# A change to a kernel

A Trainium2 kernel in Tile. Each change is traced through the code before it is run; then its result is given, and at the end why.

## The inputs

From the reference program:

~~~python
D_MODEL = 1024
BATCH = 1
SEQ = 1024
DEPTH = 1
D_MIX = D_MODEL
HEAD_DIM = 64
D_ATTN = D_MIX // 2
D_CONV = D_MIX - D_ATTN
N_HEADS = D_ATTN // HEAD_DIM
N_KV_HEADS = 2
GQA_GROUP = N_HEADS // N_KV_HEADS
D_KV = N_KV_HEADS * HEAD_DIM
WINDOW = 128
BLOCK = WINDOW
CONV_WIDTH = 31
N_BUCKETS = 32
MAX_DISTANCE = 128
D_FF = 2816
FFN_CONV_WIDTH = 3
LN_EPS = 1e-5
DEEPNORM_ALPHA = (2.0 * DEPTH) ** 0.25
DEEPNORM_BETA = (8.0 * DEPTH) ** -0.25
Q_END = D_ATTN
K_END = Q_END + D_KV
V_END = K_END + D_KV
A_END = V_END + D_CONV
D_IN = A_END + D_CONV
kernel_name = "hybrid_swa_sink_conformer_convffn_deepnorm"
_first_inputs = setup_inputs
_narrow_inputs = setup_inputs
~~~

The reference program's inputs, by name, type and shape:

~~~text
x: float32 [1, 1024, 1024]
w_in: float32 [1, 1024, 1792]
b_in: float32 [1, 1792]
attn_sinks: float32 [1, 8]
rel_bias_table: float32 [32, 8]
conv_dw_w: float32 [1, 31, 512]
conv_dw_b: float32 [1, 512]
conv_ln_g: float32 [1, 512]
conv_ln_b: float32 [1, 512]
attn_out_gain: float32 [1, 512]
conv_out_gain: float32 [1, 512]
w_out: float32 [1, 1024, 1024]
b_out: float32 [1, 1024]
ln1_g: float32 [1, 1024]
ln1_b: float32 [1, 1024]
w_up: float32 [1, 1024, 5632]
ffn_dw_w: float32 [1, 3, 5632]
ffn_dw_b: float32 [1, 5632]
w_down: float32 [1, 2816, 1024]
ln2_g: float32 [1, 1024]
ln2_b: float32 [1, 1024]
~~~

## The kernel

This version passes the check below.

~~~python
from contextlib import ExitStack
import math
import numpy as np
import concourse.bass as bass
import concourse.tile as tile
from concourse import mybir
from concourse._compat import with_exitstack
F32 = mybir.dt.float32
F32R = mybir.dt.float32r
AF = mybir.ActivationFunctionType
ALU = mybir.AluOpType
P = 128
S = 1024
D = 1024
KT = D // P
NH = 8
HD = 64
DA = 512
W = 128
NB = S // W
HALF = 512
TB = HALF // P
KW = 31
DFF = 2816
NC = DFF // P
NBUCKET = 32
EPS = 1e-5
ALPHA = 2.0 ** 0.25
NEG = -1e30
LINE = 384
GROUP = 2
ALONE = 6
SCRIPT = ('0hx00j0hxixxiiiacaaaaaaaaaaaaannnaaagaggqqgaaaqkqoAAAoAAAAAo'
          'ACAoAAllAANAAAANAlAlfNfAOOOfOffLLLLsffffsss')
SKEW = (1, 2, 5)
KOFF = (4, 5)
AHEAD = 1
LNM = (0, 0, 1, 1)
XM = (1, 1)
PT = {'x0': 'AT', 'x1': 'AS', 'glu0': 'AS', 'glu1': 'A', 'kv0': 'A', 'kv1': 'A', 'q0': 'AN', 'q1': 'A', 'v0': 'T', 'v1': 'T',
      'tail': 'T', 'out0': 'A', 'out1': 'A', 'ln0': 'A', 'ln1': 'A', 'up0': 'AY', 'up1': 'AY', 'down0': 'SNY', 'down1': 'S'}
PS = {'A': 2, 'S': 2, 'T': 2, 'Y': 1, 'N': 1}
UNIT = 512
BASE = 384
D0 = 74
LANES = {
    'raw': [D0, D0 + 2, D0 + 4], 'wh': [D0 + i for i in range(6, 12)], 'wl': [D0 + i for i in range(12, 17)],
    'z': [D0 + i for i in (17, 18, 19)], 'cy': [D0 + i for i in range(20, 28)], 'p': [D0 + i for i in range(28, 32)],
    'hank': [D0 + i for i in range(28, 32)], 'bias': [D0 + i for i in range(32, 36)], 'sq': [D0 + 36],
    'nsum': [8, 9], 'nz': [10], 'nsq': [48, 49, 50, 51], 'ph': [52, 54],
    'bo': [D0 + 20], 'g1': [D0 + 22], 'b1': [D0 + 20],
    'oh': [16, 17, 18, 19, 20, 21], 'ol': [22, 23, 24, 25, 26, 27], 'or': [28, 30],
    'gh': [40, 41, 42, 43], 'gl': [44, 45, 46, 47],
}
LANES_NORM1 = {'nsum': [68, 69], 'nz': [70], 'nsq': [64, 65, 66, 67]}
LANES_OUT1 = {'bo': [32], 'oh': [48, 49, 50, 51, 52], 'ol': [53, 54, 55, 38, 39], 'or': [34, 36]}
LANES_FFN = {'gh': [D0 + i for i in range(28, 32)], 'gl': [D0 + i for i in range(24, 28)]}
LANES_JOINT = {'z': [D0 + i for i in (17, 18, 19, 36)],
               'ts': [D0 + i for i in (32, 33, 34)], 'u': [D0 + i for i in (20, 21, 22, 23, 35)]}
FREE = [i for a in (0, 1, 2, 3, 5) for i in range(8 * a, 8 * a + 8)]
LANES_END = {'g2': [D0 + 32], 'b2': [D0 + 34], 'gh': FREE[0:6], 'gl': FREE[6:12], 'dh': FREE[12:24], 'dl': FREE[24:36]}
@with_exitstack
def hybrid_layer_kernel(
    ctx: ExitStack,
    tc: tile.TileContext,
    x, w_in, b_in, attn_sinks, rel_bias_table, conv_dw_w, conv_dw_b,
    conv_ln_g, conv_ln_b, attn_out_gain, conv_out_gain, w_out, b_out,
    ln1_g, ln1_b, w_up, ffn_dw_w, ffn_dw_b, w_down, ln2_g, ln2_b,
    c_mats, c_line, out,
):
    nc = tc.nc
    ps = ctx.enter_context(tc.tile_pool(name="ps", bufs=4, space=bass.MemoryType.PSUM))
    dr = ctx.enter_context(tc.tile_pool(name="dr", bufs=1, space=bass.MemoryType.DRAM))
    lanes = {k: list(v) for k, v in LANES.items()}
    turn = {}
    placed = {}
    def at(byte, shape, dt=F32, tag="t"):
        key = (byte, tuple(shape), dt)
        if key not in placed:
            placed[key] = nc.alloc_sbuf_tensor_at(f"{tag}_{len(placed)}", list(shape), dt, offset=BASE + byte)[:]
        return placed[key]
    def sbt(shape, tag, dt=F32):
        lane = lanes[tag]
        k = turn.get(tag, 0) % len(lane)
        turn[tag] = k + 1
        return at(lane[k] * 4 * UNIT, shape, dt, tag)
    def psA(shape=(P, 512)):
        return ps.tile(list(shape), F32, name="psA", tag="A", bufs=PS["A"])
    def psB(shape=(P, 512), tag="T"):
        return ps.tile(list(shape), F32, name="ps" + tag, tag=tag, bufs=PS[tag])
    ps_turn = {}
    def psk(key, shape=(P, 512)):
        tags = PT[key]
        k = ps_turn[key] = ps_turn.get(key, -1) + 1
        return psB(shape, tags[k % len(tags)])
    def f(ap):
        return ap.bitcast(F32)
    order = mybir.DependencyInfo(mybir.DependencyClass.NoSync, mybir.DependencyReason.DATA)
    last_load = [None]
    last_bulk = [None]
    def chain(first, last):
        if last_bulk[0] is not None:
            tc.add_manual_dep(first.ins, last_bulk[0].ins.name, order, reason="matrix products keep their order")
        last_bulk[0] = last
    last_tap = [None]
    def tap(i):
        if last_tap[0] is not None:
            tc.add_manual_dep(i.ins, last_tap[0].ins.name, order, reason="one convolution tap at a time")
        last_tap[0] = i
    def load(dst, src):
        i = nc.sync.dma_start(out=dst, in_=src).ins
        if last_load[0] is not None:
            tc.add_manual_dep(i, last_load[0].name, order, reason="loads keep their order")
        last_load[0] = i
    tiny = at(111 * 4 * UNIT, [P, 408], F32, "tiny")
    rings, top = {}, [0]
    def ring(tag, w, n):
        if tag not in rings:
            rings[tag] = [top[0], 0, n]
            top[0] += w * n
        r = rings[tag]
        o = r[0] + r[1] % r[2] * w
        r[1] += 1
        return tiny[:, o:o + w]
    HC = 4 * (KW - 1 + HALF)
    def hconv_area(H):
        return at((56 + 8 * H) * 4 * UNIT, [P, 4, KW - 1 + HALF], F32, "hconv")
    def early(o, n, parts=P):
        return at(56 * 4 * UNIT + 4 * (HC + o), [P, n], F32, "early")[0:parts, :]
    const = at(72 * 4 * UNIT, [P, 8 * P], F32, "const")
    ident = const[:, 0:P]
    nc.scalar.dma_start(out=ident, in_=c_mats[0])
    ones = const[:, P:2 * P]
    nc.vector.memset(ones, 1.0 / 512.0)
    ones1 = const[:, 2 * P:3 * P]
    nc.vector.memset(ones1, 1.0)
    par = const[:, 3 * P:6 * P].rearrange("p (i c) -> p i c", c=P)
    carry = const[:, 6 * P:6 * P + 4 * NC].rearrange("p (u t) -> p u t", t=2)
    small = const[:, 6 * P + 4 * NC:]
    mhalf = small[:, 0:4]
    nc.vector.memset(mhalf, -0.5)
    bq8 = small[:, 4:8]
    sink = small[:, 8:16]
    nsink = small[:, 16:24]
    flip = early(0, P)
    nc.scalar.dma_start(out=flip, in_=c_mats[1])
    def r128(ap):
        return ap.rearrange("(r c) -> r c", c=P)
    pr1 = early(1 * P, P)
    pr2 = early(2 * P, P)
    pr3 = early(3 * P, P)
    nc.vector.memset(pr1, 0.0)
    nc.vector.memset(pr2, 0.0)
    nc.vector.memset(pr3, 0.0)
    def head_rows(dst, src):
        for g in range(2):
            nc.scalar.dma_start(
                out=dst[:, g * HD:(g + 1) * HD],
                in_=src[g * 256:(g + 1) * 256].rearrange("(i d) -> i d", d=HD))
    head_rows(pr1[0:4, :], b_in[0:512])
    nc.scalar.dma_start(out=pr1[4:14, :], in_=r128(b_in[512:1792]))
    nc.scalar.dma_start(out=pr1[14:18, :], in_=r128(conv_dw_b))
    nc.scalar.dma_start(out=pr2[0:124, :], in_=conv_dw_w.rearrange("k (r c) -> (k r) c", c=P))
    nc.scalar.dma_start(out=pr1[18:22, :], in_=r128(conv_ln_g))
    nc.scalar.dma_start(out=pr1[22:26, :], in_=r128(conv_ln_b))
    head_rows(pr1[26:30, :], attn_out_gain)
    nc.scalar.dma_start(out=pr1[30:34, :], in_=r128(conv_out_gain))
    nc.scalar.dma_start(out=pr1[34:78, :], in_=r128(ffn_dw_b))
    nc.scalar.dma_start(out=pr1[78:122, :], in_=r128(ffn_dw_w[2]))
    nc.scalar.dma_start(out=pr3[0:88, :], in_=ffn_dw_w[0:2].rearrange("k (r c) -> (k r) c", c=P))
    def parameters():
        tp = psB()
        for i, pr in enumerate((pr1, pr2, pr3)):
            nc.tensor.transpose(out=tp[:, i * P:(i + 1) * P], in_=pr, identity=ident)
        nc.vector.tensor_copy(out=par, in_=tp[:, 0:3 * P].rearrange("p (i c) -> p i c", c=P))
        nc.vector.tensor_scalar(out=bq8, in0=par[:, 0, 0:4], scalar1=0.125, scalar2=None, op0=ALU.mult)
    def pcol(t, i):
        return par[:, t, i:i + 1]
    bk, bv = pcol(0, 4), pcol(0, 5)
    ba = [pcol(0, 6 + i) for i in range(4)]
    bg = [pcol(0, 10 + i) for i in range(4)]
    cdb = [pcol(0, 14 + i) for i in range(4)]
    clg = [pcol(0, 18 + i) for i in range(4)]
    clb = [pcol(0, 22 + i) for i in range(4)]
    gain = [pcol(0, 26 + i) for i in range(8)]
    fdb = [pcol(0, 34 + i) for i in range(2 * NC)]
    fw = [[pcol(2, i) for i in range(2 * NC)], [pcol(2, 44 + i) for i in range(2 * NC)],
          [pcol(0, 78 + i) for i in range(2 * NC)]]
    def cdw(k, c):
        return pcol(1, k * 4 + c)
    def split_part(part, tags=("wh", "wl")):
        n, m = part.shape[1], part.shape[2]
        h = sbt([P, n, m], tags[0], F32R)
        nc.scalar.copy(out=h, in_=part)
        l = sbt([P, n, m], tags[1], F32R)
        nc.gpsimd.tensor_tensor(out=l, in0=part, in1=f(h), op=ALU.subtract)
        return [h[:, j, :] for j in range(n)], [l[:, j, :] for j in range(n)]
    def split_weights(src_dma, shape=(P, KT, P), tags=("wh", "wl", "raw")):
        raw = sbt(list(shape), tags[2])
        for dst, src in src_dma(raw):
            load(dst, src)
        n = shape[1]
        hs, ls = [], []
        for k in range(2):
            h, l = split_part(raw[:, k * n // 2:(k + 1) * n // 2, :], tags)
            hs += h
            ls += l
        return hs, ls
    def cols(w, c0):
        wv = w.rearrange("(kt p) m -> p kt m", p=P)
        return lambda raw: [(raw, wv[:, :, c0:c0 + P])]
    def qcols(i):
        def g(raw):
            r = []
            for k in range(2):
                c0 = k * 256 + i * HD
                r.append((raw[:, :, k * HD:(k + 1) * HD],
                          w_in.rearrange("(kt p) m -> p kt m", p=P)[:, :, c0:c0 + HD]))
            return r
        return g
    def mm3(o, wh, wl, xh, xl):
        m = []
        for kt in range(KT):
            m.append(nc.tensor.matmul(out=o, lhsT=wh[kt], rhs=xh[kt], start=kt == 0, stop=False))
            m.append(nc.tensor.matmul(out=o, lhsT=wh[kt], rhs=xl[kt], start=False, stop=False))
        for kt in range(KT):
            m.append(nc.tensor.matmul(out=o, lhsT=wl[kt], rhs=xh[kt], start=False, stop=kt == KT - 1))
        chain(m[0], m[-1])
    def transpose_split(src, xh, xl, t, key):
        for q in range(2):
            b = psk(key)
            for k in range(4):
                kt = q * 4 + k
                nc.tensor.transpose(out=b[:, k * P:(k + 1) * P], in_=src[:, kt * P:(kt + 1) * P], identity=ident)
            bv_ = b.rearrange("p (k t) -> p k t", t=P)
            hd = xh[q][:, :, t * P:(t + 1) * P]
            nc.scalar.copy(out=hd, in_=bv_)
            nc.vector.tensor_tensor(out=xl[q][:, :, t * P:(t + 1) * P], in0=bv_, in1=f(hd), op=ALU.subtract)
    def bcast_row(v, tag):
        t = sbt([P, D], tag)
        load(t, v.partition_broadcast(P))
        return t
    def rsqrt_eps(out_, in_, n, tag="rv"):
        v = ring(tag, 4, 4)
        nc.vector.tensor_scalar(out=v[:, 0:n], in0=in_, scalar1=EPS, scalar2=None, op0=ALU.add)
        nc.gpsimd.tensor_tensor(out=out_, in0=v[:, 0:n], in1=mhalf[:, 0:n], op=ALU.pow)
    def row_stats(r):
        st = ring("st", 12, 2).rearrange("p (a b) -> p a b", a=2)
        for i in range(2):
            nc.vector.bn_stats(out=st[:, i, :], in_=r[:, i * 512:(i + 1) * 512])
        mv = ring("mv", 2, 2)
        nc.vector.bn_aggr(out=mv, in_=st.rearrange("p a b -> p (a b)"))
        rstd = ring("rstd", 1, 2)
        rsqrt_eps(rstd, mv[:, 1:2], 1)
        return mv, rstd
    def layer_norm_rows(r, g, b, H):
        mv, rstd = row_stats(r)
        if LNM[H]:
            nc.vector.scalar_tensor_tensor(out=r, in0=r, scalar=mv[:, 0:1], in1=g, op0=ALU.subtract, op1=ALU.mult)
            nc.vector.scalar_tensor_tensor(out=r, in0=r, scalar=rstd, in1=b, op0=ALU.mult, op1=ALU.add)
        else:
            nc.vector.tensor_scalar(out=r, in0=r, scalar1=mv[:, 0:1], scalar2=rstd, op0=ALU.subtract, op1=ALU.mult)
            nc.gpsimd.tensor_tensor(out=r, in0=r, in1=g, op=ALU.mult)
            nc.vector.tensor_tensor(out=r, in0=r, in1=b, op=ALU.add)
    xT = {}
    qT = {}
    vp = {}
    hconv = {}
    yA, yC, sA, sC = {}, {}, {}, {}
    x1T = {}
    acc = {}
    def area(i):
        return at(i * 4 * 4 * UNIT, [P, 4, HALF], F32R, "x")
    def pair(i):
        return area(2 * i), area(2 * i + 1)
    kt_ = at(36 * 4 * UNIT, [P, 2, S], F32R, "kh")
    kh, kl = kt_[:, 0, :], kt_[:, 1, :]
    def load_x(H):
        (h0, l0), (h1, l1) = pair(2 * H), pair(2 * H + 1)
        xT[H] = ((h0, h1), (l0, l1))
        for t in range(TB):
            xr = sbt([P, D], "raw")
            r0 = (H * TB + t) * P
            load(xr, x[r0:r0 + P, :])
            transpose_split(xr, (h0, h1), (l0, l1), t, "x%d" % H)
            yield
    def glu(H, c):
        xh, xl = [[x_[kt // 4][:, kt % 4, :] for kt in range(KT)] for x_ in xT[H]]
        wa = split_weights(cols(w_in, 768 + c * P))
        pa = psk("glu%d" % H)
        mm3(pa, *wa, xh, xl)
        wg = split_weights(cols(w_in, 1280 + c * P))
        pg = psk("glu%d" % H)
        mm3(pg, *wg, xh, xl)
        sg = sbt([P, HALF], "z")
        nc.scalar.activation(out=sg, in_=pg, func=AF.Sigmoid, bias=bg[c], scale=1.0)
        hc = hconv_area(H)[:, c, :]
        hconv[H, c] = hc
        if H == 0:
            nc.vector.memset(hc[:, 0:KW - 1], 0.0)
        else:
            nc.vector.tensor_copy(out=hc[:, 0:KW - 1], in_=hconv[0, c][:, HALF:HALF + KW - 1])
        nc.vector.scalar_tensor_tensor(out=hc[:, KW - 1:], in0=pa, scalar=ba[c], in1=sg, op0=ALU.add, op1=ALU.mult)
    def proj_kv(H):
        xh, xl = [[x_[kt // 4][:, kt % 4, :] for kt in range(KT)] for x_ in xT[H]]
        w = split_weights(cols(w_in, 512))
        p = psk("kv%d" % H)
        mm3(p, *w, xh, xl)
        kf = sbt([P, HALF], "z")
        nc.scalar.activation(out=kf, in_=p, func=AF.Identity, bias=bk, scale=1.0)
        sl = slice(H * HALF, (H + 1) * HALF)
        nc.scalar.copy(out=kh[:, sl], in_=kf)
        nc.gpsimd.tensor_tensor(out=kl[:, sl], in0=kf, in1=f(kh[:, sl]), op=ALU.subtract)
        w = split_weights(cols(w_in, 640))
        p = psk("kv%d" % H)
        mm3(p, *w, xh, xl)
        vf = sbt([P, HALF], "z")
        nc.scalar.activation(out=vf, in_=p, func=AF.Identity, bias=bv, scale=1.0)
        b = psk("v%d" % H)
        for t in range(TB):
            nc.tensor.transpose(out=b[:, t * P:(t + 1) * P], in_=vf[:, t * P:(t + 1) * P], identity=ident)
        vp_ = []
        for t in range(TB):
            v = at(((32 if H == 0 else 48) + t) * 4 * UNIT, [P, 2, 2, P], F32R, "vpad")
            nc.gpsimd.memset(f(v), 0.0)
            for g in range(2):
                cs = slice(g * HD, (g + 1) * HD)
                src = b[:, t * P + g * HD:t * P + (g + 1) * HD]
                nc.scalar.copy(out=v[:, 0, g, cs], in_=src)
                nc.vector.tensor_tensor(out=v[:, 1, g, cs], in0=src, in1=f(v[:, 0, g, cs]), op=ALU.subtract)
            vp_.append(v)
        vp[H] = vp_
    def proj_q(H):
        xh, xl = [[x_[kt // 4][:, kt % 4, :] for kt in range(KT)] for x_ in xT[H]]
        qh, ql = pair(5 if H == 0 else 0)
        qT[H] = (qh, ql)
        for i in range(4):
            w = split_weights(qcols(i))
            p = psk("q%d" % H)
            mm3(p, *w, xh, xl)
            qf = sbt([P, HALF], "z")
            nc.scalar.activation(out=qf, in_=p, func=AF.Identity, bias=bq8[:, i:i + 1], scale=0.125)
            nc.scalar.copy(out=qh[:, i, :], in_=qf)
            nc.gpsimd.tensor_tensor(out=ql[:, i, :], in0=qf, in1=f(qh[:, i, :]), op=ALU.subtract)
            yield
    def conv_pair(H, c0, dst):
        KO = KOFF[H]
        extra = {}
        for i, c in enumerate((c0, c0 + 1)):
            for k in range(KO):
                slot = 2 * i if k == 0 else 1
                prod = at(64 * 4 * UNIT + 4 * (HC + slot * HALF), [P, HALF], F32, "cp")
                nc.scalar.mul(out=prod, in_=hconv[H, c][:, k:k + HALF], mul=cdw(k, c))
                if k == 0:
                    extra[c] = prod
                else:
                    nc.gpsimd.tensor_tensor(out=extra[c], in0=extra[c], in1=prod, op=ALU.add)
        for k in range(KW - 1, KO - 1, -1):
            for c in (c0, c0 + 1):
                src = hconv[H, c][:, k:k + HALF]
                if k == KW - 1:
                    tap(nc.vector.tensor_scalar(out=dst[c], in0=src, scalar1=cdw(k, c), scalar2=cdb[c],
                                                op0=ALU.mult, op1=ALU.add))
                else:
                    tap(nc.vector.scalar_tensor_tensor(out=dst[c], in0=src, scalar=cdw(k, c), in1=dst[c],
                                                       op0=ALU.mult, op1=ALU.add))
            if k % 8 == 0:
                yield
        for c in (c0, c0 + 1):
            nc.gpsimd.tensor_tensor(out=dst[c], in0=dst[c], in1=extra[c], op=ALU.add)
    def conv(H):
        y = [sbt([P, HALF], "cy") for c in range(4)]
        for c0 in (0, 2):
            yield from conv_pair(H, c0, y)
        cyt[H] = y
    def conv_norm(H):
        y = cyt[H]
        mean = psB(tag="N")
        sums = [sbt([P, HALF], "nsum") for _ in range(2)]
        for i in range(2):
            nc.gpsimd.tensor_tensor(out=sums[i], in0=y[2 * i], in1=y[2 * i + 1], op=ALU.add)
        nc.gpsimd.tensor_tensor(out=sums[0], in0=sums[0], in1=sums[1], op=ALU.add)
        nc.tensor.matmul(out=mean, lhsT=ones, rhs=sums[0], start=True, stop=True)
        var = psB((P, 4), "N")
        sqs = []
        for c in range(4):
            nc.vector.tensor_tensor(out=y[c], in0=y[c], in1=mean, op=ALU.subtract)
            sq = sbt([P, HALF], "nsq")
            nc.scalar.square(out=sq, in_=y[c])
            sqs.append(sq)
        yield
        for t in range(TB):
            for c in range(4):
                nc.tensor.matmul(out=var[:, t:t + 1], lhsT=sqs[c][:, t * P:(t + 1) * P], rhs=ones[:, 0:1],
                                 start=c == 0, stop=c == 3)
        rstd = ring("crstd", 4, 2)
        rsqrt_eps(rstd, var, 4, "nrv")
        dg = sbt([P, TB, P], "nz")
        for t in range(TB):
            nc.vector.tensor_scalar(out=dg[:, t, :], in0=ident, scalar1=rstd[:, t:t + 1], scalar2=None, op0=ALU.mult)
        rb = psB(tag="N")
        nc.tensor.matmul(out=rb, lhsT=ones1, rhs=dg, start=True, stop=True)
        yield
        yh, yl = [[a[:, c, :] for c in range(4)] for a in pair(1)]
        sqs = []
        for c in range(4):
            nc.vector.tensor_tensor(out=y[c], in0=y[c], in1=rb, op=ALU.mult)
            nc.scalar.activation(out=y[c], in_=y[c], func=AF.Silu, bias=clb[c], scale=clg[c])
            nc.scalar.mul(out=yh[c], in_=y[c], mul=gain[4 + c])
            nc.vector.scalar_tensor_tensor(out=yl[c], in0=y[c], scalar=gain[4 + c], in1=f(yh[c]),
                                           op0=ALU.mult, op1=ALU.subtract)
            sq = sbt([P, HALF], "nsq")
            nc.scalar.square(out=sq, in_=y[c])
            sqs.append(sq)
        ms = psB((P, 4), "N")
        for t in range(TB):
            for c in range(4):
                nc.tensor.matmul(out=ms[:, t:t + 1], lhsT=sqs[c][:, t * P:(t + 1) * P], rhs=ones[:, 0:1],
                                 start=c == 0, stop=c == 3)
        s = ring("sC", 4, 2)
        rsqrt_eps(s, ms, 4, "nrv")
        yC[H] = (yh, yl)
        sC[H] = s
        yield
    def attn(H):
        bias = bias_t[0]
        s = ring("sA", 4, 2)
        sA[H] = s
        yp, pts, phs, sqs = {}, {}, {}, {}
        units = [(t, g, pr) for t in range(TB) for g in range(2) for pr in range(2)]
        def front(u):
            t, g, pr = u
            b = H * TB + t
            qh, ql = [a[:, :, t * P:(t + 1) * P] for a in qT[H]]
            gs = slice(g * HD, (g + 1) * HD)
            k0 = max(b - 1, 0) * P
            ks = slice(k0, k0 + 2 * P)
            lo = P if b == 0 else 0
            nk = 2 * P - lo
            sc = psB((P, 2, 2 * W), "S")
            pt = sbt([P, 2, 2 * W], "p")
            sm = ring("sm", 8, 6)
            m, nm, es, den = [sm[:, 2 * k:2 * k + 2] for k in range(4)]
            for i in range(2):
                for n, (a, c) in enumerate(((qh, kh), (qh, kl), (ql, kh))):
                    nc.tensor.matmul(out=sc[:, i, :], lhsT=a[gs, 2 * pr + i, :], rhs=c[gs, ks],
                                     start=n == 0, stop=n == 2)
            h0 = g * 4 + pr * 2
            for i in range(2):
                nc.vector.tensor_tensor_reduce(
                    out=pt[:, i, lo:], in0=sc[:, i, 0:nk], in1=bias[h0 // 2][:, i, lo:], op0=ALU.add, op1=ALU.max,
                    scale=1.0, scalar=-3.0e38, accum_out=m[:, i:i + 1])
            hs = slice(h0, h0 + 2)
            nc.vector.scalar_tensor_tensor(out=nm, in0=m, scalar=-1.0, in1=nsink[:, hs], op0=ALU.mult, op1=ALU.min)
            nc.vector.tensor_tensor(out=es, in0=sink[:, hs], in1=nm, op=ALU.add)
            for i in range(2):
                nc.scalar.activation(out=pt[:, i, lo:], in_=pt[:, i, lo:], func=AF.Exp, bias=nm[:, i:i + 1],
                                     scale=1.0, accum_out=den[:, i:i + 1])
            nc.scalar.activation(out=es, in_=es, func=AF.Exp)
            nc.vector.tensor_tensor(out=den, in0=den, in1=es, op=ALU.add)
            nc.vector.reciprocal(out=den, in_=den)
            for i in range(2):
                nc.gpsimd.tensor_scalar(out=pt[:, i, lo:], in0=pt[:, i, lo:], scalar1=den[:, i:i + 1],
                                        scalar2=1.0, op0=ALU.mult, op1=ALU.mult)
            pts[u] = pt
        def mid(u):
            b = H * TB + u[0]
            pt = pts.pop(u)
            tb = psB((P, 2, 2 * P))
            pT = sbt([P, 2, 2, 2 * P], "ph", F32R)
            k0 = 1 if b == 0 else 0
            for kb in range(k0, 2):
                for i in range(2):
                    nc.tensor.transpose(out=tb[:, kb, i * P:(i + 1) * P], in_=pt[:, i, kb * P:(kb + 1) * P],
                                        identity=ident)
            nc.scalar.copy(out=pT[:, 0, k0:2, :], in_=tb[:, k0:2, :])
            nc.vector.tensor_tensor(out=pT[:, 1, k0:2, :], in0=tb[:, k0:2, :], in1=f(pT[:, 0, k0:2, :]),
                                    op=ALU.subtract)
            phs[u] = pT
        def back(u):
            t, g, pr = u
            b = H * TB + t
            if (g, pr) == (0, 0):
                yp[t] = psB(tag="Y")
            pT = phs.pop(u)
            ph, pl = pT[:, 0], pT[:, 1]
            o = yp[t][:, pr * 2 * P:(pr + 1) * 2 * P]
            k0 = 1 if b == 0 else 0
            for kb in range(k0, 2):
                kblk = b - 1 + kb
                vh, vl = [vp[kblk // TB][kblk % TB][:, i, g, :] for i in range(2)]
                first = g == 0 and pr == 0 and kb == k0
                last = g == 1 and pr == 1 and kb == 1
                nc.tensor.matmul(out=o, lhsT=vh, rhs=ph[:, kb, :], start=first, stop=False)
                nc.tensor.matmul(out=o, lhsT=vh, rhs=pl[:, kb, :], start=False, stop=False)
                nc.tensor.matmul(out=o, lhsT=vl, rhs=ph[:, kb, :], start=False, stop=last)
            if (g, pr) == (1, 1):
                yh, yl = [a[:, :, t * P:(t + 1) * P] for a in qT[H]]
                yv = yp[t].rearrange("p (i q) -> p i q", q=P)
                for i in range(4):
                    nc.scalar.mul(out=yh[:, i], in_=yv[:, i], mul=gain[i])
                for i in range(4):
                    nc.vector.scalar_tensor_tensor(out=yl[:, i], in0=yv[:, i], scalar=gain[i], in1=f(yh[:, i]),
                                                   op0=ALU.mult, op1=ALU.subtract)
                sq = sbt([P, HALF], "sq")
                nc.scalar.square(out=sq, in_=yp[t])
                sqs[t] = sq
                yA[b] = (yh, yl)
        def tail(t):
            ms = psk("tail", (P, 4))
            for i in range(4):
                nc.tensor.matmul(out=ms[:, 0:1], lhsT=sqs[t][:, i * P:(i + 1) * P], rhs=ones[:, 0:1],
                                 start=i == 0, stop=i == 3)
            rsqrt_eps(s[:, t:t + 1], ms[:, 0:1], 1)
        n = len(units)
        m0, b0, t0 = SKEW
        for k in range(n + t0):
            if k < n:
                front(units[k])
            if 0 <= k - m0 < n:
                mid(units[k - m0])
            if 0 <= k - b0 < n:
                back(units[k - b0])
            if k >= t0 and (k - t0) % 4 == 3:
                tail((k - t0) // 4)
            yield
    def wout_rows(c0, q0):
        def g(raw):
            r = []
            for j in range(4):
                c = c0 + j
                if c < 4:
                    for k in range(2):
                        rows = slice(k * 256 + c * HD, k * 256 + (c + 1) * HD)
                        r.append((raw[k * HD:(k + 1) * HD, j, :], w_out[rows, q0:q0 + 256]))
            if c0 >= 4:
                r = [(raw, w_out[c0 * P:(c0 + 4) * P, q0:q0 + 256].rearrange("(c p) n -> p c n", p=P))]
            return r
        return g
    def split_wout(c0, q0):
        return split_weights(wout_rows(c0, q0), (P, 4, 256), ("oh", "ol", "or"))
    cyt = {}
    bias_t = {}
    def out_proj(H):
        ych, ycl = yC[H]
        bo = bcast_row(b_out, "bo")
        for t in range(TB):
            b = H * TB + t
            a = at((56 + 2 * b) * 4 * UNIT, [P, D], F32, "acc")
            acc[b] = a
            load(a, x[b * P:(b + 1) * P, :])
            if XM[H]:
                nc.vector.scalar_tensor_tensor(out=a, in0=a, scalar=ALPHA, in1=bo, op0=ALU.mult, op1=ALU.add)
            else:
                nc.scalar.mul(out=a, in_=a, mul=ALPHA)
                nc.gpsimd.tensor_tensor(out=a, in0=a, in1=bo, op=ALU.add)
        for q in range(4):
            wa = split_wout(0, q * 256)
            wc = split_wout(4, q * 256)
            for t in range(TB):
                b = H * TB + t
                cs = slice(q * 256, (q + 1) * 256)
                yah, yal = yA[b]
                ts_ = slice(t * P, (t + 1) * P)
                pa = psk("out%d" % H, (P, 2, 256))
                m = []
                for c in range(4):
                    m.append(nc.tensor.matmul(out=pa[:, 0, :], lhsT=yah[:, c, :], rhs=wa[0][c], start=c == 0, stop=False))
                    m.append(nc.tensor.matmul(out=pa[:, 0, :], lhsT=yah[:, c, :], rhs=wa[1][c], start=False, stop=False))
                    m.append(nc.tensor.matmul(out=pa[:, 0, :], lhsT=yal[:, c, :], rhs=wa[0][c], start=False, stop=c == 3))
                for c in range(4):
                    m.append(nc.tensor.matmul(out=pa[:, 1, :], lhsT=ych[c][:, ts_], rhs=wc[0][c], start=c == 0, stop=False))
                    m.append(nc.tensor.matmul(out=pa[:, 1, :], lhsT=ych[c][:, ts_], rhs=wc[1][c], start=False, stop=False))
                    m.append(nc.tensor.matmul(out=pa[:, 1, :], lhsT=ycl[c][:, ts_], rhs=wc[0][c], start=False, stop=c == 3))
                if H == 0:
                    chain(m[0], m[-1])
                a = acc[b][:, cs]
                nc.vector.scalar_tensor_tensor(out=a, in0=pa[:, 0, :], scalar=sA[H][:, t:t + 1], in1=a,
                                               op0=ALU.mult, op1=ALU.add)
                nc.vector.scalar_tensor_tensor(out=a, in0=pa[:, 1, :], scalar=sC[H][:, t:t + 1], in1=a,
                                               op0=ALU.mult, op1=ALU.add)
            yield
    def ln1(H, g, b):
        (h0, l0), (h1, l1) = [pair(i) for i in ((2, 3) if H == 0 else (4, 6))]
        xh, xl = (h0, h1), (l0, l1)
        x1T[H] = (xh, xl)
        for t in range(TB):
            a = acc[H * TB + t]
            layer_norm_rows(a, g, b, H)
            transpose_split(a, xh, xl, t, "ln%d" % H)
            nc.scalar.mul(out=a, in_=a, mul=ALPHA)
            yield
    def up_branch(H, u):
        xh, xl = [[x_[kt // 4][:, kt % 4, :] for kt in range(KT)] for x_ in x1T[H]]
        w = split_weights(cols(w_up, u * P))
        p = psk("up%d" % H)
        mm3(p, *w, xh, xl)
        z = sbt([P, HALF], "z")
        nc.scalar.activation(out=z, in_=p, func=AF.Identity, bias=fdb[u], scale=fw[2][u])
        if H == 0:
            nc.vector.tensor_copy(out=carry[:, u, :], in_=p[:, HALF - 2:HALF])
        nc.vector.scalar_tensor_tensor(out=z[:, 1:], in0=p[:, 0:HALF - 1], scalar=fw[1][u], in1=z[:, 1:],
                                       op0=ALU.mult, op1=ALU.add)
        nc.vector.scalar_tensor_tensor(out=z[:, 2:], in0=p[:, 0:HALF - 2], scalar=fw[0][u], in1=z[:, 2:],
                                       op0=ALU.mult, op1=ALU.add)
        if H == 1:
            nc.vector.scalar_tensor_tensor(out=z[:, 0:1], in0=carry[:, u, 1:2], scalar=fw[1][u], in1=z[:, 0:1],
                                           op0=ALU.mult, op1=ALU.add)
            nc.vector.scalar_tensor_tensor(out=z[:, 0:2], in0=carry[:, u, :], scalar=fw[0][u], in1=z[:, 0:2],
                                           op0=ALU.mult, op1=ALU.add)
        return z
    def up(H, c):
        zg = up_branch(H, c)
        nc.scalar.activation(out=zg, in_=zg, func=AF.Silu)
        zu = up_branch(H, NC + c)
        nc.vector.tensor_tensor(out=zu, in0=zu, in1=zg, op=ALU.mult)
        gh, gl = sbt([P, HALF], "gh", F32R), sbt([P, HALF], "gl", F32R)
        nc.scalar.copy(out=gh, in_=zu)
        nc.vector.tensor_tensor(out=gl, in0=zu, in1=f(gh), op=ALU.subtract)
        return gh, gl
    def wdown(c, tags=("wh", "wl", "raw")):
        return split_weights(lambda raw: [(raw.rearrange("p k m -> p (k m)"), w_down[c * P:(c + 1) * P, :])],
                             (P, 2, HALF), tags)
    def down(H, gs, ws, after=None):
        for t in range(TB):
            a = acc[H * TB + t]
            tsl = slice(t * P, (t + 1) * P)
            for ch in range(2):
                p = psk("down%d" % H)
                n = len(gs)
                for j in range(n):
                    gh, gl = gs[j]
                    wh, wl = [w[ch] for w in ws[j]]
                    nc.tensor.matmul(out=p, lhsT=gh[:, tsl], rhs=wh, start=j == 0, stop=False)
                    nc.tensor.matmul(out=p, lhsT=gh[:, tsl], rhs=wl, start=False, stop=False)
                    nc.tensor.matmul(out=p, lhsT=gl[:, tsl], rhs=wh, start=False, stop=j == n - 1)
                asl = a[:, ch * 512:(ch + 1) * 512]
                nc.vector.tensor_tensor(out=asl, in0=p, in1=asl, op=ALU.add)
            if after is not None:
                after(t)
    def ffn(H, cs):
        for c0 in range(0, len(cs), GROUP):
            group = cs[c0:c0 + GROUP]
            gs = []
            for c in group:
                gs.append(up(H, c))
                yield
            ws = [wdown(c) for c in group]
            down(H, gs, ws)
            yield
    left = {}
    turns = [0]
    sums = {n: [[a[:, k, :] for k in range(4)] for a in pair(i)] for n, i in ((1, 5), (3, 0), (2, 1), (4, 2))}
    def add(o, *terms):
        (x0, s0), (x1, s1) = terms[0], terms[1]
        nc.vector.tensor_tensor(out=o, in0=x0, in1=x1, op=ALU.add if s1 > 0 else ALU.subtract)
        for x_, s_ in terms[2:]:
            nc.vector.tensor_tensor(out=o, in0=o, in1=x_, op=ALU.add if s_ > 0 else ALU.subtract)
    def keep(n, k, o):
        h, l = [x_[k] for x_ in sums[n]]
        nc.scalar.copy(out=h, in_=o)
        nc.gpsimd.tensor_tensor(out=l, in0=o, in1=f(h), op=ALU.subtract)
    def left_sums():
        a1h, a1l = x1T[1]
        a2h, a2l = x1T[0]
        o = {}
        for k in range(4):
            p1h, p1l, p2h, p2l = [[f(a[i][:, k, :]) for i in range(2)] for a in (a1h, a1l, a2h, a2l)]
            for n in (1, 3, 2):
                o[n] = sbt([P, HALF], "u")
                if n == 1:
                    add(o[n], (p2h[0], 1), (p2h[1], 1), (p2l[0], 1), (p2l[1], 1))
                elif n == 3:
                    add(o[n], (p1h[0], 1), (p2h[0], -1), (p1l[0], 1), (p2l[0], -1))
                else:
                    add(o[n], (o[1], 1), (p1h[0], -1), (p1l[0], -1))
                keep(n, k, o[n])
            yield
    def last_sum():
        a1h, a1l = x1T[1]
        a2h, a2l = x1T[0]
        for k in range(4):
            o = sbt([P, HALF], "u")
            s2h, s2l = [f(x_[k]) for x_ in sums[2]]
            add(o, (f(a1h[1][:, k, :]), 1), (s2h, -1), (f(a1l[1][:, k, :]), 1), (s2l, -1))
            keep(4, k, o)
        def ks(a):
            return [a[:, k, :] for k in range(4)]
        left.update({1: (ks(a1h[0]), ks(a1l[0])), 2: (ks(a1h[1]), ks(a1l[1])), 3: sums[4], 4: (ks(a2h[1]), ks(a2l[1])),
                     5: sums[1], 6: sums[2], 7: sums[3]})
    def product(o, n, w):
        wh, wl = w
        xh, xl = left[n]
        m = []
        for k in range(4):
            m.append(nc.tensor.matmul(out=o, lhsT=wh[k], rhs=xh[k], start=k == 0, stop=False))
            m.append(nc.tensor.matmul(out=o, lhsT=wh[k], rhs=xl[k], start=False, stop=False))
        for k in range(4):
            m.append(nc.tensor.matmul(out=o, lhsT=wl[k], rhs=xh[k], start=False, stop=k == 3))
        chain(m[0], m[-1])
    def conv3(src, u, before):
        z = sbt([P, HALF], "z")
        nc.scalar.activation(out=z, in_=src, func=AF.Identity, bias=fdb[u], scale=fw[2][u])
        nc.vector.scalar_tensor_tensor(out=z[:, 1:], in0=src[:, 0:HALF - 1], scalar=fw[1][u], in1=z[:, 1:],
                                       op0=ALU.mult, op1=ALU.add)
        nc.vector.scalar_tensor_tensor(out=z[:, 2:], in0=src[:, 0:HALF - 2], scalar=fw[0][u], in1=z[:, 2:],
                                       op0=ALU.mult, op1=ALU.add)
        if before is not None:
            nc.vector.scalar_tensor_tensor(out=z[:, 0:1], in0=before[:, 1:2], scalar=fw[1][u], in1=z[:, 0:1],
                                           op0=ALU.mult, op1=ALU.add)
            nc.vector.scalar_tensor_tensor(out=z[:, 0:2], in0=before, scalar=fw[0][u], in1=z[:, 0:2],
                                           op0=ALU.mult, op1=ALU.add)
        return z
    def gated(zg, zu):
        nc.scalar.activation(out=zg, in_=zg, func=AF.Silu)
        nc.vector.tensor_tensor(out=zu, in0=zu, in1=zg, op=ALU.mult)
        gh, gl = sbt([P, HALF], "gh", F32R), sbt([P, HALF], "gl", F32R)
        nc.scalar.copy(out=gh, in_=zu)
        nc.vector.tensor_tensor(out=gl, in0=zu, in1=f(gh), op=ALU.subtract)
        return gh, gl
    def joint_up(c):
        raws = []
        for u in (c, NC + c):
            raw = sbt([P, KT, P], "raw")
            for dst, src in cols(w_up, u * P)(raw):
                load(dst, src)
            raws.append(raw)
        (b11, b21), (b12, b22) = [(r[:, 0:4, :], r[:, 4:8, :]) for r in raws]
        def tsum(x0, x1):
            t = sbt([P, 4, P], "ts")
            nc.vector.tensor_tensor(out=t, in0=x0, in1=x1, op=ALU.subtract)
            return t
        def prod(n, b):
            o = (psA, psB)[turns[0] % 2]()
            turns[0] += 1
            product(o, n, split_part(b))
            return o
        def usum(o, x0, x1):
            nc.vector.tensor_tensor(out=o, in0=x0, in1=x1, op=ALU.add)
        c11, c12, c21, c22 = [sbt([P, HALF], "u") for _ in range(4)]
        p1 = prod(1, b11)
        nc.scalar.copy(out=c11, in_=p1)
        t1 = tsum(b12, b11)
        t2 = tsum(b22, t1)
        p6 = prod(6, t2)
        usum(c12, p6, c11)
        t3 = tsum(b22, b12)
        p7 = prod(7, t3)
        usum(c21, p7, c12)
        p2 = prod(2, b21)
        usum(c11, p2, c11)
        zg1 = conv3(c11, c, None)
        p5 = prod(5, t1)
        usum(c22, p5, c21)
        zu0 = conv3(c22, NC + c, None)
        usum(c12, p5, c12)
        t4 = tsum(b21, t2)
        p4 = prod(4, t4)
        usum(c21, p4, c21)
        zg0 = conv3(c21, c, None)
        halo(zg1, c21, c)
        p3 = prod(3, b22)
        usum(c12, p3, c12)
        zu1 = conv3(c12, NC + c, c22[:, HALF - 2:])
        return gated(zg0, zu0), gated(zg1, zu1)
    def halo(z, before, u):
        nc.vector.scalar_tensor_tensor(out=z[:, 0:1], in0=before[:, HALF - 1:], scalar=fw[1][u], in1=z[:, 0:1],
                                       op0=ALU.mult, op1=ALU.add)
        nc.vector.scalar_tensor_tensor(out=z[:, 0:2], in0=before[:, HALF - 2:], scalar=fw[0][u], in1=z[:, 0:2],
                                       op0=ALU.mult, op1=ALU.add)
    def joint(cs, between):
        for c0 in range(0, len(cs), GROUP):
            group = cs[c0:c0 + GROUP]
            gs = [joint_up(c) for c in group]
            if c0 + GROUP >= len(cs):
                between()
            ws = [wdown(c) for c in group]
            for H in range(2):
                down(H, [g[H] for g in gs], ws)
    def finish(H, t, g, b):
        a = acc[H * TB + t]
        layer_norm_rows(a, g, b, 2 + H)
        r0 = (H * TB + t) * P
        nc.scalar.dma_start(out=out[r0:r0 + P, :], in_=a)
    def finish_last(H, t, g, b):
        a = acc[H * TB + t]
        r0 = (H * TB + t) * P
        mv, rstd = row_stats(a)
        shift = ring("shift", 1, 2)
        nc.vector.scalar_tensor_tensor(out=shift, in0=mv[:, 0:1], scalar=-1.0, in1=rstd, op0=ALU.mult, op1=ALU.mult)
        c0, c1 = slice(0, 512), slice(512, D)
        nc.scalar.activation(out=a[:, c1], in_=a[:, c1], func=AF.Identity, bias=shift, scale=rstd)
        nc.vector.scalar_tensor_tensor(out=a[:, c0], in0=a[:, c0], scalar=mv[:, 0:1], in1=g[:, c0],
                                       op0=ALU.subtract, op1=ALU.mult)
        nc.vector.scalar_tensor_tensor(out=a[:, c0], in0=a[:, c0], scalar=rstd, in1=b[:, c0],
                                       op0=ALU.mult, op1=ALU.add)
        nc.sync.dma_start(out=out[r0:r0 + P, c0], in_=a[:, c0])
        nc.vector.tensor_tensor(out=a[:, c1], in0=a[:, c1], in1=g[:, c1], op=ALU.mult)
        nc.vector.tensor_tensor(out=a[:, c1], in0=a[:, c1], in1=b[:, c1], op=ALU.add)
        nc.scalar.dma_start(out=out[r0:r0 + P, c1], in_=a[:, c1])
    def ffn_last(H, gs, cs, g, b):
        gs = gs + [up(H, c) for c in cs[len(gs):]]
        ws = [wdown(c, ("dh", "dl", "raw")) for c in cs]
        def after(t):
            (finish if t < TB - 1 else finish_last)(H, t, g, b)
        down(H, gs, ws, after)
    def drain(*gens):
        gens = list(gens)
        while gens:
            for g in list(gens):
                try:
                    next(g)
                except StopIteration:
                    gens.remove(g)
    def rel_line():
        oneh = early(4 * P, LINE, NBUCKET + 1)
        nc.scalar.dma_start(out=oneh, in_=c_line)
        tab = early(4 * P + LINE, NH, NBUCKET + 1)
        nc.vector.memset(tab, 1.0)
        nc.scalar.dma_start(out=tab[0:NBUCKET, :], in_=rel_bias_table)
        nc.scalar.dma_start(out=sink, in_=attn_sinks.partition_broadcast(P))
        nc.vector.tensor_scalar(out=nsink, in0=sink, scalar1=-1.0, scalar2=None, op0=ALU.mult)
        lps = psB()
        nc.tensor.matmul(out=lps[0:NH, 0:LINE], lhsT=tab, rhs=oneh, start=True, stop=True)
        line = early(4 * P + LINE + NH, LINE, NH)
        nc.vector.tensor_copy(out=line, in_=lps[0:NH, 0:LINE])
        dline = dr.tile([NH, LINE], F32, name="dline")
        nc.scalar.dma_start(out=dline, in_=line)
        dl = dline[0:NH, 0:2 * W]
        hank = []
        for h2 in range(NH // 2):
            hank.append(sbt([P, 2, 2 * W], "hank"))
            nc.scalar.dma_start(
                out=hank[h2],
                in_=bass.AP(tensor=dl.tensor, offset=dl.offset + 2 * h2 * LINE, ap=[[1, P], [LINE, 2], [1, 2 * W]]))
        return hank
    def rel_spread(hank):
        bias = []
        for h2 in range(NH // 2):
            bp = psB()
            nc.tensor.matmul(out=bp, lhsT=flip, rhs=hank[h2], start=True, stop=True)
            bias.append(sbt([P, 2, 2 * W], "bias"))
            nc.scalar.copy(out=bias[h2].rearrange("p h k -> p (h k)"), in_=bp)
        return bias
    def glus(H):
        for c in range(4):
            glu(H, c)
            yield
    alone, both = list(range(ALONE)), list(range(ALONE, NC))
    def once(step):
        step()
        yield
    def line_bias():
        hank = rel_line()
        yield
        bias_t[0] = rel_spread(hank)
        yield
    norm1 = []
    def first_norm():
        norm1.extend((bcast_row(ln1_g, 'g1'), bcast_row(ln1_b, 'b1')))
        yield from ln1(0, *norm1)
    def second_conv_norm():
        lanes.update(LANES_NORM1)
        yield from conv_norm(1)
    def second_out():
        lanes.update(LANES_OUT1)
        for i, _ in enumerate(out_proj(1)):
            if i == 1:
                lanes.update(LANES_FFN)
            yield
    def second_norm():
        lanes.update(LANES_JOINT)
        yield from ln1(1, *norm1)
    steps = {'0': glus(0), 'h': line_bias(), 'j': once(lambda: proj_kv(0)), 'i': proj_q(0), 'x': load_x(1),
             'c': conv(0), 'a': attn(0), 'n': conv_norm(0), 'g': glus(1), 'k': once(lambda: proj_kv(1)),
             'q': proj_q(1), 'A': attn(1), 'o': out_proj(0), 'l': first_norm(), 'C': conv(1),
             'N': second_conv_norm(), 'f': ffn(0, alone), 'O': second_out(), 'L': second_norm(),
             's': left_sums()}
    drain(load_x(0))
    parameters()
    for k in SCRIPT:
        if k in 'cC':
            drain(steps[k])
        else:
            next(steps[k], None)
    drain(*steps.values())
    last_sum()
    first = []
    def between():
        lanes.update(LANES_END)
        first.extend(up(1, c) for c in alone[:AHEAD])
    joint(both, between)
    g2, b2 = bcast_row(ln2_g, 'g2'), bcast_row(ln2_b, 'b2')
    for t in range(TB):
        finish(0, t, g2, b2)
    ffn_last(1, first, alone, g2, b2)
_INS = ['x', 'w_in', 'b_in', 'attn_sinks', 'rel_bias_table', 'conv_dw_w', 'conv_dw_b', 'conv_ln_g', 'conv_ln_b',
        'attn_out_gain', 'conv_out_gain', 'w_out', 'b_out', 'ln1_g', 'ln1_b', 'w_up', 'ffn_dw_w', 'ffn_dw_b',
        'w_down', 'ln2_g', 'ln2_b']
def _constants():
    mats = np.stack([np.eye(P, dtype=np.float32), np.fliplr(np.eye(P, dtype=np.float32))])
    line = np.zeros((NBUCKET + 1, LINE), np.float32)
    for s in range(LINE):
        d = 2 * W - 1 - s
        if 0 <= d < W:
            half = NBUCKET // 2
            b = d if d < half else min(half + int(math.log(d / half) / math.log(W / half) * (NBUCKET - half)), NBUCKET - 1)
            line[b, s] = 1.0
        else:
            line[NBUCKET, s] = NEG
    return mats, line
def kernel(**inputs):
    import concourse.bacc as _bacc
    from concourse.bass_utils import run_bass_kernel_spmd as _run
    nc = _bacc.Bacc("TRN2", target_bir_lowering=False, num_devices=1, dynamic_dma_scratch_size=256)
    arrays, args = {}, []
    mats, line = _constants()
    given = dict(inputs)
    for name in _INS + ['c_mats', 'c_line']:
        if name == 'c_mats':
            a = mats
        elif name == 'c_line':
            a = line
        else:
            a = np.ascontiguousarray(given[name])
            if name != 'rel_bias_table':
                a = a.reshape(a.shape[1:])
        arrays[f"in_{name}"] = a
        args.append(nc.dram_tensor(f"in_{name}", a.shape, mybir.dt.from_np(a.dtype), kind="ExternalInput").ap())
    args.append(nc.dram_tensor("out_0", (S, D), F32, kind="ExternalOutput").ap())
    nc.alloc_sbuf_tensor("held", [P, (BASE - 384) // 4 + 111 * UNIT + 408], F32)
    with tile.TileContext(nc, auto_bufs=True, schedule_with_timeline_sim=True) as tc:
        hybrid_layer_kernel(tc, *args)
    r = _run(nc, [arrays], core_ids=[0])
    return r.results[0]["out_0"].reshape(1, S, D)
~~~

## The check

Each version is built for the chip and then run in the instruction-level simulator with its race detector on. The run must end, and the outputs must be finite and agree with the reference within bounds. A version can fail by a data race, a semaphore race, a deadlock, NaN or inf, wrong values, a read of memory that it has not written, or a refusal by the build. The simulator fills memory that was never written with NaN and refuses most reads of bytes that still belong to an earlier tile. Tile gives a tile its slot at its first write; tiles of one tag take their slots in the order in which the code first writes them, while other ready work may be reordered; a deadlock over slots is found when the kernel is built. The race detector takes semaphore waits and drains, with what follows from them, as order. Queue order serves between TensorE's matmuls and transposes, except in the row-tile case below; on another engine it does not order a compute instruction's write after an earlier compute instruction's read, whatever the distance. It also counts as data races, when nothing orders them, two engines on one PSUM bank and 32-partition quadrant, reads included; two matmuls from different row tiles of one tiling mode into one bank and quadrant; and two Pool instructions in which different Q7 cores both read or both write the same 16 partitions, the cores being counted from each operand's start partition. A wait on an engine's compute instruction covers its earlier compute instructions. Most reads of SBUF or PSUM bytes last written under another tensor's name are refused, padding included.

## Change 1, to the kernel above

~~~diff
--- before.py
+++ after.py
@@ -38,6 +38,7 @@
 LNM = (0, 0, 1, 1)
 XM = (1, 1)
 PT = {'x0': 'AT', 'x1': 'AS', 'glu0': 'AS', 'glu1': 'A', 'kv0': 'A', 'kv1': 'A', 'q0': 'AN', 'q1': 'A', 'v0': 'T', 'v1': 'T',
+      'joint': 'ATSATSYN',
       'tail': 'T', 'out0': 'A', 'out1': 'A', 'ln0': 'A', 'ln1': 'A', 'up0': 'AY', 'up1': 'AY', 'down0': 'SNY', 'down1': 'S'}
 PS = {'A': 2, 'S': 2, 'T': 2, 'Y': 1, 'N': 1}
 UNIT = 512
@@ -56,7 +57,8 @@
 LANES_OUT1 = {'bo': [32], 'oh': [48, 49, 50, 51, 52], 'ol': [53, 54, 55, 38, 39], 'or': [34, 36]}
 LANES_FFN = {'gh': [D0 + i for i in range(28, 32)], 'gl': [D0 + i for i in range(24, 28)]}
 LANES_JOINT = {'z': [D0 + i for i in (17, 18, 19, 36)],
-               'ts': [D0 + i for i in (32, 33, 34)], 'u': [D0 + i for i in (20, 21, 22, 23, 35)]}
+               'ts': [D0 + i for i in (32, 33, 34)], 'u': [D0 + i for i in (20, 21, 22, 23)],
+               'wl': [D0 + i for i in (12, 13, 14, 15, 16, 35)]}
 FREE = [i for a in (0, 1, 2, 3, 5) for i in range(8 * a, 8 * a + 8)]
 LANES_END = {'g2': [D0 + 32], 'b2': [D0 + 34], 'gh': FREE[0:6], 'gl': FREE[6:12], 'dh': FREE[12:24], 'dl': FREE[24:36]}
 @with_exitstack
@@ -621,23 +623,28 @@
     def wdown(c, tags=("wh", "wl", "raw")):
         return split_weights(lambda raw: [(raw.rearrange("p k m -> p (k m)"), w_down[c * P:(c + 1) * P, :])],
                              (P, 2, HALF), tags)
-    def down(H, gs, ws, after=None):
-        for t in range(TB):
-            a = acc[H * TB + t]
-            tsl = slice(t * P, (t + 1) * P)
-            for ch in range(2):
-                p = psk("down%d" % H)
-                n = len(gs)
-                for j in range(n):
-                    gh, gl = gs[j]
+    def down(H, gs, ws, after=None, key=None, together=1):
+        units = [(t, ch) for t in range(TB) for ch in range(2)]
+        n = len(gs)
+        for u0 in range(0, len(units), together):
+            block = units[u0:u0 + together]
+            p = [psk(key or "down%d" % H) for _ in block]
+            m = []
+            for j in range(n):
+                gh, gl = gs[j]
+                for o, (t, ch) in zip(p, block):
+                    tsl = slice(t * P, (t + 1) * P)
                     wh, wl = [w[ch] for w in ws[j]]
-                    nc.tensor.matmul(out=p, lhsT=gh[:, tsl], rhs=wh, start=j == 0, stop=False)
-                    nc.tensor.matmul(out=p, lhsT=gh[:, tsl], rhs=wl, start=False, stop=False)
-                    nc.tensor.matmul(out=p, lhsT=gl[:, tsl], rhs=wh, start=False, stop=j == n - 1)
-                asl = a[:, ch * 512:(ch + 1) * 512]
-                nc.vector.tensor_tensor(out=asl, in0=p, in1=asl, op=ALU.add)
-            if after is not None:
-                after(t)
+                    m.append(nc.tensor.matmul(out=o, lhsT=gh[:, tsl], rhs=wh, start=j == 0, stop=False))
+                    m.append(nc.tensor.matmul(out=o, lhsT=gh[:, tsl], rhs=wl, start=False, stop=False))
+                    m.append(nc.tensor.matmul(out=o, lhsT=gl[:, tsl], rhs=wh, start=False, stop=j == n - 1))
+            if key is not None:
+                chain(m[0], m[-1])
+            for o, (t, ch) in zip(p, block):
+                asl = acc[H * TB + t][:, ch * 512:(ch + 1) * 512]
+                nc.vector.tensor_tensor(out=asl, in0=o, in1=asl, op=ALU.add)
+                if after is not None and ch == 1:
+                    after(t)
     def ffn(H, cs):
         for c0 in range(0, len(cs), GROUP):
             group = cs[c0:c0 + GROUP]
@@ -711,12 +718,12 @@
             nc.vector.scalar_tensor_tensor(out=z[:, 0:2], in0=before, scalar=fw[0][u], in1=z[:, 0:2],
                                            op0=ALU.mult, op1=ALU.add)
         return z
-    def gated(zg, zu):
-        nc.scalar.activation(out=zg, in_=zg, func=AF.Silu)
-        nc.vector.tensor_tensor(out=zu, in0=zu, in1=zg, op=ALU.mult)
+    def gated(zg, zu, o):
+        nc.scalar.activation(out=o, in_=zg, func=AF.Silu)
+        nc.vector.tensor_tensor(out=o, in0=zu, in1=o, op=ALU.mult)
         gh, gl = sbt([P, HALF], "gh", F32R), sbt([P, HALF], "gl", F32R)
-        nc.scalar.copy(out=gh, in_=zu)
-        nc.vector.tensor_tensor(out=gl, in0=zu, in1=f(gh), op=ALU.subtract)
+        nc.scalar.copy(out=gh, in_=o)
+        nc.vector.tensor_tensor(out=gl, in0=o, in1=f(gh), op=ALU.subtract)
         return gh, gl
     def joint_up(c):
         raws = []
@@ -728,16 +735,15 @@
         (b11, b21), (b12, b22) = [(r[:, 0:4, :], r[:, 4:8, :]) for r in raws]
         def tsum(x0, x1):
             t = sbt([P, 4, P], "ts")
-            nc.vector.tensor_tensor(out=t, in0=x0, in1=x1, op=ALU.subtract)
+            nc.gpsimd.tensor_tensor(out=t, in0=x0, in1=x1, op=ALU.subtract)
             return t
         def prod(n, b):
-            o = (psA, psB)[turns[0] % 2]()
-            turns[0] += 1
+            o = psk("joint")
             product(o, n, split_part(b))
             return o
         def usum(o, x0, x1):
             nc.vector.tensor_tensor(out=o, in0=x0, in1=x1, op=ALU.add)
-        c11, c12, c21, c22 = [sbt([P, HALF], "u") for _ in range(4)]
+        c11, c12, c21 = [sbt([P, HALF], "u") for _ in range(3)]
         p1 = prod(1, b11)
         nc.scalar.copy(out=c11, in_=p1)
         t1 = tsum(b12, b11)
@@ -748,21 +754,24 @@
         p7 = prod(7, t3)
         usum(c21, p7, c12)
         p2 = prod(2, b21)
-        usum(c11, p2, c11)
-        zg1 = conv3(c11, c, None)
+        usum(p2, p2, c11)
+        zg1 = conv3(p2, c, None)
+        t4 = tsum(b21, t2)
         p5 = prod(5, t1)
-        usum(c22, p5, c21)
-        zu0 = conv3(c22, NC + c, None)
         usum(c12, p5, c12)
-        t4 = tsum(b21, t2)
+        usum(p5, p5, c21)
+        zu0 = conv3(p5, NC + c, None)
+        last = ring("last", 2, 4)
+        nc.scalar.copy(out=last, in_=p5[:, HALF - 2:])
         p4 = prod(4, t4)
-        usum(c21, p4, c21)
-        zg0 = conv3(c21, c, None)
-        halo(zg1, c21, c)
+        usum(p4, p4, c21)
+        zg0 = conv3(p4, c, None)
+        halo(zg1, p4, c)
+        g0 = gated(zg0, zu0, p5)
         p3 = prod(3, b22)
-        usum(c12, p3, c12)
-        zu1 = conv3(c12, NC + c, c22[:, HALF - 2:])
-        return gated(zg0, zu0), gated(zg1, zu1)
+        usum(p3, p3, c12)
+        zu1 = conv3(p3, NC + c, last)
+        return g0, gated(zg1, zu1, p4)
     def halo(z, before, u):
         nc.vector.scalar_tensor_tensor(out=z[:, 0:1], in0=before[:, HALF - 1:], scalar=fw[1][u], in1=z[:, 0:1],
                                        op0=ALU.mult, op1=ALU.add)
@@ -776,7 +785,7 @@
                 between()
             ws = [wdown(c) for c in group]
             for H in range(2):
-                down(H, [g[H] for g in gs], ws)
+                down(H, [g[H] for g in gs], ws, None, "joint", 4)
     def finish(H, t, g, b):
         a = acc[H * TB + t]
         layer_norm_rows(a, g, b, 2 + H)
~~~

### Trace

1. Hunks, in order.
   - `PT` gains `'joint': 'ATSATSYN'`, eight PSUM tiles per cycle over tags A, T, S, Y, N.
   - `LANES_JOINT` takes lane D0+35 from `'u'` (now 4 lanes) and gives it to `'wl'` (now 6).
   - `down` gains `key` and `together`. It opens several PSUM tiles at once and chains their matmuls.
   - `gated` gains an output `o`, which callers pass as a PSUM tile.
   - `joint_up`: `tsum` moves to Pool; `prod` draws from `psk("joint")`; `c22` goes; sums are formed in place in PSUM; `ring("last", 2, 4)` is added; `t4` moves ahead of `p5`; `g0` is formed before `p3`.
   - `joint` calls `down(..., None, "joint", 4)`.

2. PSUM slots. `PS` gives A 2, S 2, T 2, Y 1, N 1, which is 8 banks. One 'ATSATSYN' cycle uses A, T and S twice and Y and N once, so tile i+8 needs a slot that tile i or another tile of its tag has released. In `joint_up` the order is p1, p6, p7, p2, p5, p4, p3, at indices 0 to 6, and the next chunk starts at 7. The longest-lived are p5 (index 4, released by `gated(zg0, zu0, p5)`) and p4 (index 5, released by `gated(zg1, zu1, p4)`). The latter waits for p3 at index 6. The next tiles of their tags come at 9 and 10, later than everything those releases need. Is there a cycle? None.

3. `down` with `together` 4. Eight units make two blocks, each holding four consecutive indices, so four distinct slots. Their releases need only that block's matmuls and adds. `chain(m[0], m[-1])` points backwards in program order, as do the chains in `product` and in the `mm3` of `between`. The `up1` tiles (A, then Y) that `between` inserts are released without any later tile. Each accumulation group sits in its own bank, so interleaving the four groups' `start` flags clears nothing of the others. This closes.

4. Operands. `usum(p2, p2, c11)` and `tensor_tensor(out=o, in0=zu, in1=o)` have one PSUM and one SBUF input each. The Trainium skill's PSUM page allows VectorE at most one PSUM tensor input and 4-byte writes, and both hold. `activation(out=o, in_=zg)` writes fp32 PSUM from ScalarE, which is legal. The Pool `tsum` reads `raw` halves and `ts` lanes, all SBUF and all from partition 0, so PSUM is not touched and each Q7 core keeps its own partitions.

5. `ring("last", 2, 4)`. Widths times depths: rv 16, st 24, mv 4, rstd 2, sm 48, sA 8, crstd 8, nrv 16, sC 8, shift 2, last 8, which is 144 of 408 columns. `last` is written from `p5[:, HALF - 2:]` after `usum(p5, p5, c21)` and before `gated(..., p5)` overwrites p5. Good.

6. The moved `t4`. `'ts'` has three lanes, D0+32, 33 and 34, and `joint_up` takes four `ts` buffers: t1, t2, t3, t4. For the first chunk the turns are 0, 1, 2, 3, so t4 is on lane index 3 % 3 = 0, which is t1's. Who still needs t1? The new order is `t4 = tsum(b21, t2)` and then `p5 = prod(5, t1)`. `at` returns the same placed tensor for the same byte, shape and dtype, so t1 and t4 are one object. `split_part(t1)` therefore reads b21 − t2 instead of b12 − b11. Before the change, `p5` was formed before `t4`. In the second chunk the turns are 4 to 7, with t1 on 4 % 3 = 1 and t4 on 7 % 3 = 1, the same clash. Every chunk has it. p5 enters both `usum(c12, p5, c12)` and `usum(p5, p5, c21)`, so zu0 and zu1 are wrong. The name is the same, so this read is not refused; it gives finite wrong numbers.

7. `'u'` with four lanes. `left_sums` takes three per k, and o[1] is used for n = 2 within the same k. `joint_up` takes three, none read after its own chunk. This closes.

8. `'wl'` with D0+35, at its start. `bias[3]` occupies D0+35 and is read in `front` of `attn(1)`. `SCRIPT` has 8 + 13 = 21 'A' steps before the first 'L', and `attn` yields 16 + 5 = 21 times, so the last bias read precedes the lane change. No `wl` lives across a yield, since the matmuls that read it are emitted in the same step. The start closes.

9. `'wl'` with D0+35, at its end. `LANES_END` sets `'b2': [D0 + 34]`, and `bcast_row` makes it `[P, D]`, 1024 fp32 columns. That is 4096 bytes, with 2048 per lane, so b2 fills D0+34 and D0+35. `LANES_END` has no `'wl'` entry, so the six lanes stay in force. The code order at the end is:
   - `g2, b2 = bcast_row(...)` loads b2;
   - `finish(0, t, g2, b2)` reads it;
   - `ffn_last(1, first, alone, ...)` runs `up(1, c)` for the five chunks left, since `AHEAD` is 1.

   Each `up` makes two branches, and each branch's `split_weights` takes two `wl` buffers: 20 in all over six lanes, so D0+35 is written at least three times.

10. Who reads b2 afterwards? `after(t)` calls `finish` and `finish_last` for half 1. With `LNM[3]` = 1, `finish` runs `scalar_tensor_tensor(..., in1=b, ...)` over all 1024 columns. Columns 512 to 1023 then hold bytes last written as a `wl` tensor. `wdown` there uses `dh`, `dl` and `raw`, which does not restore them, and nothing reloads b2. The previous `'wl'` ended at D0+16, clear of b2. The check refuses most reads of bytes last written under another tensor's name. Overlap dependencies follow program order (b2 load, `wl` writes, b2 reads), so this occurs on every schedule that keeps them.

11. Weighing. Two faults are certain: t4 over t1 (wrong values, seen only when outputs are compared after the run) and `wl` over the second half of b2 (a refused read during the run, at `finish(1, 0, ...)`). The refusal stops the run before any comparison. The forecast is a read of another tensor's data, with wrong values as the fallback if that read were let through.

Verdict before the run: it reads memory that it has not written, or goes out of bounds (chance of passing: 2 in 100).

### Result

The version read memory that it had not written, or went out of bounds.

~~~text
RuntimeError: Attempt to read data for sbuf tensor b2_161_8311 (id: 168) accessed memory that's potentially conflicting with
  - wl_146_4535 (line 82, id: 153)
~~~

## Trying a fix

Steps 9 and 10 found it: `b2_161_8311` (id 168) is the tensor read, `wl_146_4535` (id 153, line 82) the conflicting one on D0+35. `LANES_END` must return `'wl'` to five lanes before b2 loads. Step 6's clash needs `t4` formed after `prod(5, t1)`.

~~~diff
--- before.py
+++ after.py
@@ -61,5 +61,6 @@
                'wl': [D0 + i for i in (12, 13, 14, 15, 16, 35)]}
 FREE = [i for a in (0, 1, 2, 3, 5) for i in range(8 * a, 8 * a + 8)]
-LANES_END = {'g2': [D0 + 32], 'b2': [D0 + 34], 'gh': FREE[0:6], 'gl': FREE[6:12], 'dh': FREE[12:24], 'dl': FREE[24:36]}
+LANES_END = {'g2': [D0 + 32], 'b2': [D0 + 34], 'gh': FREE[0:6], 'gl': FREE[6:12], 'dh': FREE[12:24], 'dl': FREE[24:36],
+             'wl': [D0 + i for i in range(12, 17)]}
 @with_exitstack
 def hybrid_layer_kernel(
@@ -757,6 +758,6 @@
         usum(p2, p2, c11)
         zg1 = conv3(p2, c, None)
+        p5 = prod(5, t1)
         t4 = tsum(b21, t2)
-        p5 = prod(5, t1)
         usum(c12, p5, c12)
         usum(p5, p5, c21)
~~~

After `between` no `wl` touches D0+35, so b2 keeps both lanes. The last group's two `wdown` calls take four consecutive turns of five lanes, so none overwrites another. `split_part(t1)` now precedes the write of `t4` on the same lane, and t2 survives. The six lanes stay in force for the joint chunks before that. The remaining risk is wrong values in the reordered PSUM work, which the refusal could have hidden; recounting finds none. Chance of passing: 88 in 100.

The patched version passed the check.

The run confirms that the refused read is gone and that the outputs agree; the patched version was not run on a chip. The patch cures both faults, but no run tested the `t4` hunk alone. It gives up the early `t4` and the sixth `wl` lane from `between` on. "must return" and "needs" are too strong: b2 on lanes that are free at the end, or a fourth `ts` lane, would also serve.

## Why change 1 failed

A `[P, D]` row takes two lanes, and every tag that takes a turn between its load and its last read has to stay off both. `LANES_JOINT` and `LANES_END` decide this. Before the change `'wl'` ended at D0+16, so its rotation could not reach b2, and `t4` was formed after `prod(5, t1)` had read t1.

The second rule is that a rotating buffer may be written again only after its last read in program order. Otherwise, if the new buffer has the same byte, shape and dtype, the later reader gets the new contents under the same name, and no refusal follows.

By the code a chip would be harmed too: weight remainders would be added as LayerNorm bias to output rows 512 to 1023, columns 512 to 1023 (not run).

The trace in hindsight. Steps 9 and 10 decided it, and they hold. The result settles that this read is refused. Step 10's "on every schedule" rests on a rule for tensors that `alloc_sbuf_tensor_at` placed on shared bytes under different names: Tile orders accesses to them like overlapping accesses to one tensor.

Step 6 named a second fault. The code supports it, but the failing run stopped without showing it, and no run had it alone. The patched version does not have it. That version keeps the PSUM rotation, the in-place sums and the ring, so its pass also answers steps 2 to 5, for the simulator only.

To carry over. When a lane is added to a rotating tag, compare it with the full byte span of every tensor, loaded before or after, that is still to be read while that list stays in force, counting all the lanes of a tensor wider than one. When a buffer's allocation moves earlier, check that the buffer its turn reuses has had its last read.
